# A change to a kernel

A Trainium2 kernel in raw Bass. Each change is traced through the code before it is run; then its result is given, and at the end why.

## The inputs

From the reference program:

~~~python
D_MODEL = 1024
BATCH = 1
SEQ = 128
DEPTH = 2
DEC_BATCH = 1
DEC_SEQ = 512
PAST_LEN = 128
GRID_W = 64
HEAD_DIM = 64
ROPE_BASE = 10000.0
Q_BLOCK = 128
NORM_EPS = 1e-6
NEG_INF = -1e30
DA_HEADS = 4
DA_QK = 32
DA_V = 2 * DA_QK
NA_HEADS = 4
NA_WIN_R = 8
NA_WIN_C = 16
NA_QCOLS = 16
NA_KCOLS = 2 * NA_WIN_C
SW_HEADS = 4
SW_KV_HEADS = 2
SW_WINDOW = 128
SW_BLOCK = SW_WINDOW
MLA_HEADS = 4
MLA_Q_RANK = 256
MLA_KV_RANK = 128
MLA_NOPE = 64
MLA_ROPE = 32
MLA_V = 64
N_BRANCH = 4
BRANCH_WIDTH = D_MODEL // 4
N_EXPERTS = 16
EC_CAPACITY = 2
D_EXPERT = 1024
IN_SIZES = (
    DA_HEADS * 2 * DA_QK, DA_HEADS * 2 * DA_QK, DA_HEADS * DA_V,
    NA_HEADS * HEAD_DIM, NA_HEADS * HEAD_DIM, NA_HEADS * HEAD_DIM,
    SW_HEADS * HEAD_DIM, SW_KV_HEADS * HEAD_DIM, SW_KV_HEADS * HEAD_DIM,
    MLA_Q_RANK, MLA_KV_RANK, MLA_ROPE,
)
IN_DIM = sum(IN_SIZES)
kernel_name = "hybrid_diffusion_prefix_step"
~~~

The reference program's inputs, by name, type and shape:

~~~text
x_prompt: float32 [1, 128, 1024]
x_sample: float32 [1, 512, 1024]
cache_diff_k: float32 [1, 2, 128, 4, 64]
cache_diff_v: float32 [1, 2, 128, 4, 64]
cache_na_k: float32 [1, 2, 128, 4, 64]
cache_na_v: float32 [1, 2, 128, 4, 64]
cache_swa_k: float32 [1, 2, 128, 2, 64]
cache_swa_v: float32 [1, 2, 128, 2, 64]
cache_mla_ckv: float32 [1, 2, 128, 128]
cache_mla_kpe: float32 [1, 2, 128, 32]
c: float32 [1, 1024]
c_ctx: float32 [1024]
w_mod: float32 [2, 1024, 6144]
b_mod: float32 [2, 6144]
g_norm1: float32 [2, 1024]
g_norm2: float32 [2, 1024]
w_in: float32 [2, 1024, 2464]
da_lambda: float32 [2, 4, 32]
da_subln: float32 [2, 64]
na_rpb: float32 [2, 4, 15, 31]
sw_sink: float32 [2, 4]
mla_q_norm: float32 [2, 256]
mla_w_uq: float32 [2, 256, 384]
mla_kv_norm: float32 [2, 128]
mla_w_ukv: float32 [2, 128, 512]
w_gate: float32 [2, 1024, 4096]
w_branch: float32 [2, 4, 256, 1024]
w_out: float32 [2, 1024, 1024]
w_router: float32 [2, 1024, 16]
w_e_gate: float32 [2, 16, 1024, 1024]
w_e_up: float32 [2, 16, 1024, 1024]
w_e_down: float32 [2, 16, 1024, 1024]
g_final: float32 [1024]
~~~

## The kernel

This version passes the check below. Parts that the changes do not touch are left out, as marked.

~~~python
import math
from contextlib import ExitStack
import numpy as np
import concourse.bass as bass
from concourse import mybir
F32 = mybir.dt.float32
F32R = mybir.dt.float32r
U32 = mybir.dt.uint32
ALU = mybir.AluOpType
ACT = mybir.ActivationFunctionType
AX = mybir.AxisListType
D, L, P = 1024, 2, 128
NS, NP = 512, 128
T = (NS + NP) // P
TS = NS // P
KD = D // P
GRID_W, HEADS, HD, DQK = 64, 4, 64, 32
NOPE, ROPE_D = 64, 32
DM_ = NOPE + ROPE_D
QR, KVR = 256, 128
NE, DE, CAP_S, CAP_P = 16, 1024, 64, 16
CAP = CAP_S + CAP_P
EPS = 1e-6
IN_DIM = 2464
AQ, AK, AV, BQ, BK, BV, CQ, CK, CV, DCQ, DCKV, DKPE = (
    0, 256, 512, 768, 1024, 1280, 1536, 1792, 1920, 2048, 2304, 2432)
DRQ = DKPE - NOPE
NEG = -1e30
LAM_INIT = [0.8 - 0.6 * math.exp(-0.3 * l) for l in range(L)]
NW = 512
KC = 2
NQ = KD // KC
RING = 8
HIGH = 4
WIN_N = [512, 512, 512, 512, IN_DIM - 2048]
N_MOD = 6 * D // NW
NG_IN, NG_GATE = 5, 8
CH_MOD = NQ * N_MOD * L
CH_IN, CH_GATE = NQ * NG_IN, (NQ + 1) * NG_GATE
CH_DENSE = CH_IN + CH_GATE + 2 * NQ
CH_EXP = 6 * NQ
CH_GATE0 = 2 * NQ
LOOPED = NE // 2 - 1
CH_LAYER = CH_DENSE + NE * CH_EXP
N_CHUNKS = CH_MOD + L * CH_LAYER
SIG = 6
O_COL = {"A": AQ, "B": BQ, "C": CQ, "D": DCQ}
O_BLOCKS = [AQ, AQ + 128, BQ, BQ + 128, CQ, CQ + 128, DCQ, DCQ + 128]
BLOCKS = [("D", 0), ("D", 1), ("D", 2), ("D", 3), ("A", 0), ("B", 0), ("A", 1), ("B", 1), ("C", 0), ("C", 1)]
# ... lines 50 to 72 left out
UNITS, N_PASS = plan_units()
N_UNIT = len(UNITS)
UNIT_OF = {p: i for i, u in enumerate(UNITS) for p in u["passes"]}
FIRST_UNIT = {bi: min(i for i, u in enumerate(UNITS) if u["bi"] == bi) for bi in range(len(BLOCKS))}
LAST_UNIT = {bi: max(i for i, u in enumerate(UNITS) if u["bi"] == bi) for bi in range(len(BLOCKS))}
SCALE = {"A": DQK ** -0.5, "B": HD ** -0.5, "C": HD ** -0.5, "D": DM_ ** -0.5}
PREP_AT = {}
for _bi in range(1, len(BLOCKS)):
    for _g in range(4):
        PREP_AT.setdefault(FIRST_UNIT[_bi - 1] + 1 + _g, []).append((_bi, _g))
A_UNITS = [i for i, u in enumerate(UNITS) if u["br"] == "A"]
B_UNITS = [i for i, u in enumerate(UNITS) if u["br"] == "B"]
N_C = sum(1 for u in UNITS if u["br"] == "C")
C_BEFORE = [sum(1 for u in UNITS[:i] if u["br"] == "C") for i in range(N_UNIT + 1)]
ADDS = [sum(1 for r in range(q) if r // T % 4) for q in range(8 * T + 1)]
A_BEFORE = [sum(1 for a in A_UNITS if a < i) for i in range(N_UNIT + 1)]
TAIL_BEFORE = [sum(1 for u in UNITS[:i] if len(u["kb"]) > 4) for i in range(N_UNIT + 1)]
def segments(u):
    out, col = [], 0
    runs = [(0, 1)] if u["kb"][0] == 0 else []
    rest = [k for k in u["kb"] if k]
    runs.append((rest[0], len(rest)))
    for k0, n in runs:
        a, w = k0 * P, n * P
        while w:
            s = min(w, NW - col % NW)
            out.append((col, a, s))
            col, a, w = col + s, a + s, w - s
    return out
def chunk_no(l, c):
    return CH_MOD + l * CH_LAYER + c
def width_of(g):
    c = (g - CH_MOD) % CH_LAYER
    return WIN_N[-1] if CH_MOD <= g < N_CHUNKS and CH_IN - NQ <= c < CH_IN else NW
def by_pool(g):
    l, c = divmod(g - CH_MOD, CH_LAYER)
    return g >= CH_MOD and g % 4 == 3 and (c >= CH_DENSE or (c < HIGH and l > 0))
LOW_POOL = [sum(map(by_pool, range(g + 1))) for g in range(N_CHUNKS + HIGH)]
LOW_DVE = [g + 1 - LOW_POOL[g] for g in range(N_CHUNKS + HIGH)]
def hybrid_step(nc, x_prompt, x_sample, cache_diff_k, cache_diff_v, cache_na_k, cache_na_v, cache_swa_k,
                cache_swa_v, cache_mla_ckv, cache_mla_kpe, c, c_ctx, w_mod, b_mod, g_norm1, g_norm2, w_in,
                da_lambda, da_subln, na_rpb, sw_sink, mla_q_norm, mla_w_uq, mla_kv_norm, mla_w_ukv, w_gate,
                w_branch, w_out, w_router, w_e_gate, w_e_up, w_e_down, g_final,
                k_ident, k_rope, k_mask_na, k_mask_sw,
                y_prompt, y_sample, new_diff_k, new_diff_v, new_na_k, new_na_v, new_swa_k, new_swa_v,
                new_mla_ckv, new_mla_kpe):
    ctx = ExitStack()
    with ctx:
        def sb(name, shape, dt=F32):
            return ctx.enter_context(nc.sbuf_tensor(name, shape, dt))
        def sem(name):
            return ctx.enter_context(nc.semaphore(name))
        x_dram = nc.dram_tensor("x_resid", (T * P, D), F32, kind="Internal").ap()
        xn_dram = nc.dram_tensor("x_normed", (T * P, D), F32, kind="Internal").ap()
        mod_dram = nc.dram_tensor("mod_rows", (L, 2, 6 * D), F32, kind="Internal").ap()
        rpb_dram = nc.dram_tensor("rpb_padded", (L, HEADS * 15, 127), F32, kind="Internal").ap()
        def over(name, shape, base, first):
            return nc.alloc_sbuf_tensor_at(name, shape, F32R, offset=(base + 31) // 32 * 32 + 4 * first)
        ring_at = nc.sbuf_base
        ring = sb("ring", [P, RING, KC, NW])
        low = over("low", [P, RING, KC, NW], ring_at, 0)
        high = sb("high", [P, HIGH, KC, NW], F32R)
        hT = [sb("hT_high", [P, KD, T * P], F32R), sb("hT_low", [P, KD, T * P], F32R)]
        WORK_N = T * IN_DIM
        work_at = nc.sbuf_base
        work = sb("work", [P, WORK_N])
        ATT_N = 2 * KD * T * P
        att_at = nc.sbuf_base
        att = sb("att", [P, ATT_N])
        u = work[:, :].rearrange("p (m n) -> p m n", m=T)
        merged = work[:, 0:T * D].rearrange("p (m n) -> p m n", m=T)
# ... lines 144 to 216 left out
        ps = [ctx.enter_context(nc.psum_tensor(f"bank{i}", [P, 1024], F32)) for i in range(4)]
        def bank(i, a=0, b=NW):
            return ps[i // 2][:, NW * (i % 2) + a:NW * (i % 2) + b]
        const_in = sem("const_in")
        ring_full = [sem(f"ring_full{i}") for i in range(RING)]
        ring_used = sem("ring_used")
        high_done, low_dve, low_pool = sem("high_done"), sem("low_dve"), sem("low_pool")
# ... lines 224 to 269 left out
        N_CONST = 6 + 2 * L
        N_SMALL = 18
        N_KV = 8
        BUF = 2
        def tok_in(l, m):
            if l == 0:
                return x_sample[0, m * P:(m + 1) * P, :] if m < TS else x_prompt[0]
            return x_dram[m * P:(m + 1) * P, :]
        def xn_of(q):
            return xn_att if q % 2 and q < 2 * L else xn_work
        def xn_store(l, m):
            return 16 * ((3 if m % 2 == 0 else 2) * l + m // 2 + 1)
        def w_chunk(w, n0, width, kq):
            return w.rearrange("(k p) n -> p k n", p=P)[:, kq * KC:(kq + 1) * KC, n0:n0 + width]
        def three(out, lhs, rhs_high, rhs_low, start, stop):
            nc.tensor.matmul(out, lhs[0], rhs_high, start=start, stop=False)
            nc.tensor.matmul(out, lhs[0], rhs_low, start=False, stop=False)
            return nc.tensor.matmul(out, lhs[1], rhs_high, start=False, stop=stop)
        def u_counts(l, g):
            return 13 * l + g // 2 + 1, 12 * l + (g + 1) // 2
        def k_src(br, b, kb):
            if br == "A":
                return c_ka[:, 128 * b:128 * b + 128] if kb == 0 else u[:, kb - 1, AK + 128 * b:AK + 128 * b + 128]
            if br == "B":
                return c_kb[:, 128 * b:128 * b + 128] if kb == 0 else u[:, kb - 1, BK + 128 * b:BK + 128 * b + 128]
            return c_kc[:, :] if kb == 0 else u[:, kb - 1, CK:CK + 128]
        def v_src(un, kb):
            h = un["head"]
            if un["br"] == "D":
                return vmla[:, kb, 64 * h:64 * h + 64]
            if un["br"] == "C":
                h = h // 2
            cv, off = {"A": (c_va, AV), "B": (c_vb, BV), "C": (c_vc, CV)}[un["br"]]
            return cv[:, 64 * h:64 * h + 64] if kb == 0 else u[:, kb - 1, off + 64 * h:off + 64 * h + 64]
        def gain_col(l, w, k, m):
            a = ((l * 2 + w) * KD + k) * 2 + (1 if m < TS else 0)
            return amod[:, a:a + 1]
        def shift_col(l, w, k, m):
            a = ((l * 6 + 3 * w) * KD + k) * 2 + (1 if m < TS else 0)
            return modcol[:, a:a + 1]
        block = ctx.enter_context(nc.Block())
        @block.sync
        def _(sp):
            sp.dma_start(ident[:, :], k_ident).then_inc(const_in, 16)
            with nc.allow_non_contiguous_dma("columns of small vectors"):
                sp.dma_start(cT[:, 0, :], c_ctx.rearrange("(k p) -> p k", p=P)).then_inc(const_in, 16)
                sp.dma_start(cT[:, 1, :], c[0].rearrange("(k p) -> p k", p=P)).then_inc(const_in, 16)
                for w, g in ((0, g_norm1), (1, g_norm2)):
                    for l in range(L):
                        sp.dma_start(gn_col[:, 2 * l + w, :], g[l].rearrange("(k p) -> p k", p=P)).then_inc(const_in, 16)
            sp.dma_start(rope[:, :, :], k_rope.rearrange("(m p) n -> p m n", p=P)).then_inc(const_in, 16)
            sp.dma_start(mask_na[:, :], k_mask_na).then_inc(const_in, 16)
            sp.dma_start(mask_sw[:, :, :], k_mask_sw).then_inc(const_in, 16)
            def fill(slot, src, used, width=NW):
                if used is not None:
                    sp.wait_ge(ring_used, used)
                sp.dma_start(ring[:, slot, :, 0:width], src).then_inc(ring_full[slot], 16)
            for l in range(L):
                w3 = w_mod[l].rearrange("(k p) n -> p k n", p=P)
# ... lines 329 to 335 left out
            for l in range(L):
                if l:
                    sp.wait_ge(ot_tr, 2 * T * l)
                    sp.wait_ge(lg_full, l)
                    sp.wait_ge(on_ready, T * l)
                row = lambda a: a.rearrange("(a n) -> a n", a=1)
                small = [
# ... lines 343 to 352 left out
                for dst, src in small:
                    sp.dma_start(dst, src).then_inc(small_in, 16)
                if l:
                    sp.wait_ge(xe_tr, 2 * NE * (l - 1) + 2)
                for dst, src in [
                    (c_ka, cache_diff_k[0, l].rearrange("t h n -> t (h n)")),
# ... lines 359 to 363 left out
                    (c_ckv, cache_mla_ckv[0, l]),
                    (c_kpe[:, 0:64], cache_mla_ckv[0, l][:, 0:64]),
                    (c_kpe[:, 64:96], cache_mla_kpe[0, l]),
                ]:
                    sp.dma_start(dst, src).then_inc(small_in, 16)
                n = 0
                def cache_out():
                    sp.wait_ge(u_act, 13 * (l + 1))
                    sp.wait_ge(u_dve, 12 * (l + 1))
                    sp.wait_ge(cn_ready, T * (l + 1))
                    for dst, src in [(new_mla_ckv[0, l], u[:, T - 1, DCKV:DCKV + KVR]), (new_mla_kpe[0, l], u[:, T - 1, DKPE:DKPE + ROPE_D])] + [
                            (dst[0, l].rearrange("t h n -> t (h n)"), u[:, T - 1, c0:c0 + h * 64])
                            for dst, c0, h in ((new_diff_k, AK, HEADS), (new_diff_v, AV, HEADS), (new_na_k, BK, HEADS),
                                               (new_na_v, BV, HEADS), (new_swa_k, CK, 2), (new_swa_v, CV, 2))]:
                        sp.dma_start(dst, src).then_inc(kv_out, 16)
                def dense(w, n0, width=NW, chunks=NQ):
                    nonlocal n
                    for kq in range(chunks):
                        if n == CH_IN + RING:
                            cache_out()
                        g = chunk_no(l, n)
                        fill(g % RING, w_chunk(w, n0, width, kq), g - RING + 1, width)
                        n += 1
                for j in range(NG_IN):
                    dense(w_in[l], j * NW, WIN_N[j])
                for j in range(NG_GATE):
                    half, br = j // 4, j % 4
                    dense(w_gate[l], br * D + half * NW)
                    dense(w_branch[l, br], half * NW, chunks=1)
                for j in range(2):
                    dense(w_out[l], j * NW)
                g0 = chunk_no(l, CH_DENSE)
                def matrix(w, n, g, i):
                    for k in range(KD):
                        slot = (g + k) % RING
                        src = w[l].rearrange("e (k p) n -> p e k n", p=P)[:, bass.ds(n, 1), k:k + 1, :]
                        sp.wait_ge(ring_used, i * (2 * CH_EXP) + (g + k - RING + 1))
                        sp.dma_start(ring[:, slot, :, :].rearrange("p h n -> p (h n)"),
                                     src.rearrange("p e k n -> p (e k n)")).then_inc(ring_full[slot], 16)
                def expert(e, i, last=False):
                    g = g0 + CH_GATE0 + e * CH_EXP
                    matrix(w_e_up, i * 2 + e, g, i)
                    if not last:
                        matrix(w_e_gate, i * 2 + (e + 1), g + 2 * NQ, i)
                    matrix(w_e_down, i * 2 + e, g + (2 if last else 4) * NQ, i)
                matrix(w_e_gate, 0, g0, 0)
                with sp.Fori(0, LOOPED) as i:
                    expert(0, i)
                    expert(1, i)
                expert(0, LOOPED)
                expert(1, LOOPED, last=True)
            for j in range(HIGH):
                g = N_CHUNKS + j
                fill(g % RING, w_chunk(w_e_down[L - 1, NE - 1], 0, NW, j), g - RING + 1)
        @block.tensor
        def _(pe):
            mm, tr = nc.tensor.matmul, nc.tensor.transpose
            def split_done(g, i=None):
                s, n = (low_pool, LOW_POOL[g]) if by_pool(g) else (low_dve, LOW_DVE[g])
                if i is None:
                    pe.wait_ge(s, n)
                else:
                    pe.wait_ge(s, i * (2 * CH_EXP // 4 * (1 if by_pool(g) else 3)) + n)
            def turn4(dst, src, done):
                for k in range(4):
                    ins = tr(dst(k), src(k), ident[:, :])
                ins.then_inc(done, 1)
            pe.wait_ge(const_in, 16 * N_CONST)
            pe.wait_ge(cs_ready, 4)
            pe.sem_inc(mod_tr, BUF - 1)
            def cols(j, row):
                pe.wait_ge(mod_row, row + BUF)
                pe.wait_ge(mod_col, row + (BUF - 1))
                pe.sem_inc(pe_held, 1)
                for b in range(4):
                    ins = tr(bank(2 + j, 2 * b, 2 * b + 2), modrow[:, j, b * P:(b + 1) * P], ident[0:2, 0:2])
                ins.then_inc(mod_tr, 1)
            for l in range(L):
                with pe.Fori(0, N_MOD // 2) as i:
                    def rows(j):
                        for kq in range(NQ):
                            c = NQ * j + kq
                            pe.wait_ge(low_dve, i * (2 * NQ) + (l * NQ * N_MOD + c + 1))
                            for k in range(KC):
                                kk = kq * KC + k
                                ins = three(bank(j)[0:2, :], [t[:, kk, :] for t in csT], high[:, c % HIGH, k, :], low[:, c % RING, k, :],
                                            kk == 0, kk == KD - 1)
                            ins.then_inc(ring_used, 1)
                    for j in range(2):
                        rows(j)
# ... lines 454 to 456 left out
            for l in range(L):
                q1, q2 = 2 * l, 2 * l + 1
                def norm_turn(q, m, banks):
                    t = T * q + m
                    pe.wait_ge(xn_ready, t + 1)
                    if m >= 2:
                        pe.wait_ge(norm_low, 2 * (t - 1))
                    for half in range(2):
                        b = banks + 2 * (m % 2) + half
                        turn4(lambda k: bank(b, k * P, (k + 1) * P),
                              lambda k: xn_of(q)[:, m % 2, (4 * half + k) * P:(4 * half + k + 1) * P], norm_tr)
# ... lines 468 to 470 left out
                def w_in_part(n, m, kq):
                    q, g = T * n + m, chunk_no(l, NQ * n + kq)
                    for k in range(KC):
                        kk = kq * KC + k
                        ins = three(bank(q % 8, 0, WIN_N[n]), [t[:, kk, m * P:(m + 1) * P] for t in hT],
                                    high[:, g % HIGH, k, 0:WIN_N[n]], low[:, g % RING, k, 0:WIN_N[n]], kk == 0, kk == KD - 1)
                    if kq == NQ - 1 and m < T - 1:
                        ins.then_inc(u_full, 1)
                    if m == T - 1:
                        ins.then_inc(ring_used, 1)
                norm_turn(q1, 0, 4)
                for m in range(T):
# ... lines 483 to 551 left out
                def scores(ui):
                    un = UNITS[ui]
                    if ui == FIRST_UNIT[un["bi"]]:
                        pe.wait_ge(prep_ev, 4 * len(BLOCKS) * l + 4 * (un["bi"] + 1))
                    for (r0, rn), p in zip(un["rows"], un["passes"]):
                        if p >= 2:
                            pe.wait_ge(p_ready, N_PASS * l + p - 1)
                        b = un["bi"] % 2
                        for col, a, w in segments(un):
                            ins = mm(ps[p % 2][:, col:col + w], qT[r0:r0 + rn, b, un["m"] * P:(un["m"] + 1) * P],
                                     kT[r0:r0 + rn, b, a:a + w], start=True, stop=True)
                        ins.then_inc(s_full, 1)
                def turn(ui):
                    un = UNITS[ui]
                    if un["br"] == "A":
                        pe.wait_ge(w_ready, len(A_UNITS) * l + A_BEFORE[ui] + 1)
                    else:
                        pe.wait_ge(p_ready, N_PASS * l + un["passes"][0] + 1)
                    if ui:
                        pe.wait_ge(t_act, N_UNIT * l + ui)
                        pe.wait_ge(t_dve, TAIL_BEFORE[N_UNIT] * l + TAIL_BEFORE[ui])
                    for i in range(len(un["kb"])):
                        ins = tr(ps[2][:, i * P:(i + 1) * P], prob[:, un["passes"][0] % 4, i * P:(i + 1) * P], ident[:, :])
                    ins.then_inc(t_full, 1)
                def values(ui):
                    un = UNITS[ui]
                    pe.wait_ge(t_act, N_UNIT * l + ui + 1)
                    pe.wait_ge(t_dve, TAIL_BEFORE[N_UNIT] * l + TAIL_BEFORE[ui + 1])
                    if ui:
                        pe.wait_ge(o_ev, N_UNIT * l + ui)
                    for i, kb in enumerate(un["kb"]):
                        ins = mm(bank(6, 0, HD), probT[:, ui % 2, i * P:(i + 1) * P], v_src(un, kb),
                                 start=(i == 0), stop=(i == len(un["kb"]) - 1))
                    ins.then_inc(o_full, 1)
# ... lines 586 to 605 left out
                for j in range(NG_GATE):
                    for kq in range(NQ + 1):
                        g = chunk_no(l, CH_IN + (NQ + 1) * j + kq)
                        split_done(g)
                        for m in range(T):
# ... lines 611 to 625 left out
                            if m < T - 1 and kq == NQ:
                                ins.then_inc(b_full, 1)
                        ins.then_inc(ring_used, 1)
                pe.wait_ge(g_mul, NG_GATE * T * (l + 1))
                for m in range(T):
# ... lines 631 to 636 left out
                def w_out_part(half, m, kq):
                    g = chunk_no(l, CH_DENSE - 2 * NQ + NQ * half + kq)
                    for k in range(KC):
                        kk = kq * KC + k
                        ins = three(bank((T * half + m) % 8), [t[:, kk, m * P:(m + 1) * P] for t in mergedT],
                                    high[:, g % HIGH, k, :], low[:, g % RING, k, :], kk == 0, kk == KD - 1)
                    if kq == NQ - 1 and m < T - 1:
                        ins.then_inc(wo_full, 1)
                    if m == T - 1:
                        ins.then_inc(ring_used, 1)
                for kq in range(NQ):
                    split_done(chunk_no(l, CH_DENSE - 2 * NQ + kq))
# ... lines 649 to 679 left out
                def rows_turn(b, fills):
                    pe.wait_ge(xe_in[b], fills)
                    for half in range(2):
                        for k in range(4):
                            kk = 4 * half + k
                            ins = tr(bank(6 + half, k * CAP, (k + 1) * CAP), xe[0:CAP, b, kk * P:(kk + 1) * P], ident[0:CAP, 0:CAP])
                        ins.then_inc(xe_tr, 1)
# ... lines 687 to 689 left out
                def matrix(g, i, first, stat, before=()):
                    for k in range(KD):
                        for at, step in before:
                            if at == k:
                                step()
                        split_done(g + k, i)
                        for half in range(2):
                            ins = three(bank(first + half)[0:CAP, :], stat(k), high[:, (g + k) % HIGH, half, :],
                                        low[:, (g + k) % RING, half, :], k == 0, k == KD - 1)
                        ins.then_inc(ring_used, 1)
                def expert(e, i, last=False):
                    g = g0 + CH_GATE0 + e * CH_EXP
                    n_exp = i * 2 + (NE * l + e)
                    def turn_next():
                        rows_turn(1 - e, i * 16 + 16 * (NE // 2 * l + (1 if e == 0 else 2)))
                    def turn_hid():
                        for half in range(2):
                            pe.wait_ge(hid_ready, n_exp * 2 + (half + 1 + BUF))
                            for k in range(4):
                                kk = 4 * half + k
                                ins = tr(bank(6 + half, k * CAP, (k + 1) * CAP), hid[0:CAP, kk * P:(kk + 1) * P], ident[0:CAP, 0:CAP])
                            ins.then_inc(hid_tr, 1)
                    def silu_read(half):
                        return lambda: pe.wait_ge(silu_ready, n_exp * 2 + (half + 1))
                    def hid_in(half):
                        return lambda: pe.wait_ge(hidT_low, n_exp * 2 + (half + 1))
                    rows_of = lambda b: lambda kk: [t[:, b, kk, :] for t in xeT]
                    matrix(g, i, 2, rows_of(e), [] if last else [(2, turn_next)])
                    if not last:
                        pe.wait_ge(xe_ready, n_exp * 2 + 4)
                        matrix(g + 2 * NQ, i, 0, rows_of(1 - e), [(0, silu_read(1)), (NQ, turn_hid)])
                    else:
                        turn_hid()
                    pe.wait_ge(y_ready, n_exp + 1)
                    matrix(g + (2 if last else 4) * NQ, i, 4, lambda kk: [t[:, kk, :] for t in hidT], [(0, hid_in(0)), (4, hid_in(1))])
                pe.wait_ge(xe_ready, 2 * NE * l + 2)
                matrix(g0, 0, 0, lambda kk: [t[:, 0, kk, :] for t in xeT])
                with pe.Fori(0, LOOPED) as i:
                    expert(0, i)
                    expert(1, i)
                expert(0, LOOPED)
                expert(1, LOOPED, last=True)
        @block.scalar
        def _(act):
            A = nc.scalar.activation
            def split_high(g, i=None):
                if i is None:
                    act.wait_ge(ring_full[g % RING], 16 * (g // RING + 1))
                    if g >= HIGH:
                        act.wait_ge(ring_used, g - HIGH + 1)
                else:
                    act.wait_ge(ring_full[g % RING], i * (16 * 2 * CH_EXP // RING) + 16 * (g // RING + 1))
                    act.wait_ge(ring_used, i * (2 * CH_EXP) + (g - HIGH + 1))
                w = width_of(g)
                A(high[:, g % HIGH, :, 0:w], ring[:, g % RING, :, 0:w], ACT.Copy).then_inc(high_done, 1)
            def high_part(dst, src, done):
                return A(dst, src.rearrange("p (k n) -> p k n", k=4), ACT.Copy).then_inc(done, 1)
            act.wait_ge(const_in, 16 * N_CONST)
            for b in range(2):
                act.sem_inc(mod_out[b], 16)
            for g in range(2):
                A(csf[:, :, g], cT[:, g, :], ACT.Silu).then_inc(cs_ready, 1)
            act.wait_ge(cs_ready, 2)
            A(csT[0][:, :, :], csf[:, :, :], ACT.Copy).then_inc(cs_ready, 1)
            for g in range(HIGH):
                split_high(g)
            for l in range(L):
                with act.Fori(0, N_MOD // 2) as i:
                    for j in range(2):
                        act.wait_ge(mod_row, i * 2 + (l * N_MOD + j - 1 + BUF))
                        act.dma_start(bm[:, j, :], b_mod[l:l + 1, bass.ds((i * 2 + j) * NW, NW)].broadcast_to([2, NW])).then_inc(bm_full[j], 16)
                        for kq in range(NQ):
                            g = l * NQ * N_MOD + NQ * j + kq + HIGH
                            act.wait_ge(ring_full[g % RING], i * 16 + 16 * (g // RING + 1))
                            act.wait_ge(ring_used, i * (2 * NQ) + (g - HIGH + 1))
                            A(high[:, g % HIGH, :, :], ring[:, g % RING, :, :], ACT.Copy).then_inc(high_done, 1)
                        act.wait_ge(mod_row, i * 2 + (l * N_MOD + j + 1 + BUF))
                        act.dma_start(mod_dram[l][:, bass.ds((i * 2 + j) * NW, NW)], modrow[:, j, :]).then_inc(mod_out[j], 16)
            act.wait_ge(amod_ready, 2 * L)
            for l in range(L):
                q1, q2 = 2 * l, 2 * l + 1
                def std(q, m):
                    t = T * q + m
                    act.wait_ge(var_ready, t + 1)
                    A(sd[:, m:m + 1], var[:, m:m + 1], ACT.Sqrt).then_inc(sd_ready, 1)
                def modulate(q, m, banks):
                    t = T * q + m
                    for half in range(2):
                        act.wait_ge(norm_tr, 2 * t + half + 1)
                        b = banks + 2 * (m % 2) + half
                        for k in range(4):
                            kk = 4 * half + k
                            ins = A(bank(b, k * P, (k + 1) * P), bank(b, k * P, (k + 1) * P), ACT.Identity,
                                    bias=shift_col(l, q % 2, kk, m), scale=gain_col(l, q % 2, kk, m))
                        ins.then_inc(mod_done, 1)
                        act.wait_ge(mod_done, 2 * t + half + 1)
                        high_part(hT[0][:, 4 * half:4 * half + 4, m * P:(m + 1) * P], bank(b), norm_high)
# ... lines 787 to 791 left out
                for n in range(NG_IN):
                    for kq in range(NQ):
                        g = chunk_no(l, NQ * n + kq)
                        if kq == NQ - 1:
                            for m in range(T):
                                q = T * n + m
                                if q % 2 == 0:
                                    if m < T - 1:
                                        act.wait_ge(u_full, (T - 1) * (NG_IN * l + n) + m + 1)
                                    else:
                                        act.wait_ge(ring_used, g + 1)
                                    A(u[:, m, n * NW:n * NW + WIN_N[n]], bank(q % 8, 0, WIN_N[n]), ACT.Copy).then_inc(u_act, 1)
                        split_high(g + HIGH)
# ... lines 805 to 868 left out
                for j in range(NG_GATE):
                    for kq in range(NQ + 1):
                        g = chunk_no(l, CH_IN + (NQ + 1) * j + kq)
                        if kq == NQ - 1:
                            for m in range(T):
# ... lines 874 to 876 left out
                                else:
                                    act.wait_ge(ring_used, g + 1)
                                if q >= SIG:
                                    act.wait_ge(g_mul, NG_GATE * T * l + q - SIG + 1)
# ... lines 881 to 899 left out
                def rows_high(b, mods):
                    for half in range(2):
                        act.wait_ge(xe_mod, mods + (half + 1))
                        high_part(xeT[0][:, b, 4 * half:4 * half + 4, :], bank(6 + half, 0, 4 * CAP), xe_high)
                def silu(half, n, used):
                    act.wait_ge(ring_used, used)
                    act.wait_ge(hid_ready, n * 2 + BUF)
                    A(sil[0:CAP, half, :], bank(half)[0:CAP, :], ACT.Silu).then_inc(silu_ready, 1)
                def expert(e, i, last=False):
                    n_exp = i * 2 + (NE * l + e)
                    for j in range((4 if last else 6) * NQ):
                        g = g0 + CH_GATE0 + e * CH_EXP + j
                        if j == 4 and not last:
                            rows_high(1 - e, n_exp * 2 + 2)
                        if j == 4 * NQ and not last:
                            for half in range(2):
                                silu(half, n_exp + 1, i * (2 * CH_EXP) + g)
                        if j == (2 * NQ if last else 3 * NQ + 1):
                            for half in range(2):
                                act.wait_ge(hid_tr, n_exp * 2 + (half + 1))
                                high_part(hidT[0][:, 4 * half:4 * half + 4, :], bank(6 + half, 0, 4 * CAP), hidT_high)
                        split_high(g + HIGH, i)
# ... lines 922 to 935 left out
        def _(dve):
            V = nc.vector
            steps = [0]
            def then(ins):
                steps[0] += 1
                ins.then_inc(dve_step, 1)
                dve.wait_ge(dve_step, steps[0])
            def split_low(g):
                if by_pool(g):
                    return
                dve.wait_ge(high_done, g + 1)
                w = width_of(g)
                V.tensor_tensor(low[:, g % RING, :, 0:w], ring[:, g % RING, :, 0:w], high[:, g % HIGH, :, 0:w].bitcast(F32),
                                ALU.subtract).then_inc(low_dve, 1)
            def low_part(dst, src, top, done):
                V.tensor_tensor(dst, src.rearrange("p (k n) -> p k n", k=4), top.bitcast(F32), ALU.subtract).then_inc(done, 1)
            def backwards(ap):
                dims = [list(d) for d in ap.ap]
                step, n = dims[-1]
                return bass.AP(ap.tensor, ap.offset + step * (n - 1), dims[:-1] + [[-step, n]])
            def rope_tile(X, cos, sin, tmp, heads, q):
                t = tmp.rearrange("p (h a j q) -> p h a j q", h=heads, a=2, j=2)
                for j in range(2):
                    s = sin.rearrange("p (o a j q) -> p o a j q", o=1, a=2, j=2)[:, :, :, j, :].broadcast_to([P, heads, 2, q])
                    then(V.tensor_tensor(t[:, :, :, j, :], X[:, :, :, 1 - j, :], s, ALU.mult))
                flat = X.rearrange("p h a j q -> p h (a j q)")
                cc = cos.rearrange("p (o n) -> p o n", o=1).broadcast_to([P, heads, 4 * q])
                then(V.tensor_tensor(flat, flat, cc, ALU.mult))
                return V.tensor_tensor(flat, flat, tmp.rearrange("p (h n) -> p h n", h=heads), ALU.add)
# ... lines 965 to 975 left out
            for l in range(L):
                with dve.Fori(0, N_MOD // 2) as i:
                    for j in range(2):
                        q0 = l * N_MOD + j
                        for kq in range(NQ):
                            g = l * NQ * N_MOD + NQ * j + kq + HIGH
                            dve.wait_ge(high_done, i * (2 * NQ) + (g + 1))
                            V.tensor_tensor(low[:, g % RING, :, :], ring[:, g % RING, :, :], high[:, g % HIGH, :, :].bitcast(F32),
                                            ALU.subtract).then_inc(low_dve, 1)
                        dve.wait_ge(ring_used, i * (2 * NQ) + (NQ * q0 + NQ))
                        dve.wait_ge(bm_full[j], i * 16 + 16 * (l * (N_MOD // 2) + 1))
                        dve.wait_ge(mod_tr, i * 2 + (q0 - 1 + BUF))
                        dve.wait_ge(mod_out[j], i * 16 + 16 * (l * (N_MOD // 2) + 1))
                        V.tensor_tensor(modrow[:, j, :], bank(j)[0:2, :], bm[:, j, :], ALU.add).then_inc(mod_row, 1)
                        dve.wait_ge(mod_tr, i * 2 + (q0 + BUF))
                        V.tensor_copy(modcol_all[:, bass.ds(i * 16 + q0 * 8, 8)], bank(3 - j, 0, 8)).then_inc(mod_col, 1)
            dve.wait_ge(mod_tr, L * N_MOD + BUF)
            V.tensor_copy(modcol[:, (L * N_MOD - 1) * 8:L * N_MOD * 8], bank(3, 0, 8)).then_inc(mod_col, 1)
# ... lines 994 to 1003 left out
            def stats(q, m, last=False):
# ... lines 1005 to 1018 left out
                else:
                    V.tensor_scalar(xn_of(q)[:, m % 2, :], xt[:, m, :], rstd[:, m:m + 1], None, ALU.mult).then_inc(xn_ready, 1)
            def norm_lows(q, m, banks):
                t = T * q + m
                for half in range(2):
                    ks = slice(4 * half, 4 * half + 4)
                    dve.wait_ge(norm_high, 2 * t + half + 1)
                    low_part(hT[1][:, ks, m * P:(m + 1) * P], bank(banks + 2 * (m % 2) + half), hT[0][:, ks, m * P:(m + 1) * P], norm_low)
            for l in range(L):
# ... lines 1028 to 1034 left out
                for n in range(NG_IN):
                    for kq in range(NQ):
                        g = chunk_no(l, NQ * n + kq)
                        if kq == NQ - 1:
                            for m in range(T):
                                q = T * n + m
                                if q % 2:
                                    if m < T - 1:
                                        dve.wait_ge(u_full, (T - 1) * (NG_IN * l + n) + m + 1)
                                    else:
                                        dve.wait_ge(ring_used, g + 1)
                                    V.tensor_copy(u[:, m, n * NW:n * NW + WIN_N[n]], bank(q % 8, 0, WIN_N[n])).then_inc(u_dve, 1)
                        split_low(g + HIGH)
# ... lines 1048 to 1056 left out
                for m in range(TS):
                    X = u[:, m, DKPE:DKPE + 32].rearrange("p (h a j q) -> p h a j q", h=1, a=2, j=2)
# ... lines 1059 to 1071 left out
                if l:
                    dve.wait_ge(pad_out, 16 * l)
                V.tensor_scalar(rpad[:, 48:79], backwards(rraw[:, :]), 1.0 / SCALE["B"], None, ALU.mult).then_inc(pad_ready, 1)
                for m in range(T):
                    dve.wait_ge(qm_full, T * l + m + 1)
# ... lines 1077 to 1080 left out
                    if m == T - 1:
                        V.tensor_copy(dst, src).then_inc(qm_ready, 1)
                        continue
                    then(V.tensor_copy(dst, src))
                    X = dst.rearrange("p (h n) -> p h n", h=HEADS)[:, :, NOPE:DM_].rearrange("p h (a j q) -> p h a j q", a=2, j=2)
# ... lines 1086 to 1090 left out
                def combine(v):
                    w = len(UNITS[v]["kb"]) * P
                    p1, p2 = UNITS[v]["passes"]
                    dve.wait_ge(p_ready, N_PASS * l + p2 + 1)
                    then(V.reciprocal(cmap[:, v % 4:v % 4 + 1], sm[:, p2 % 8:p2 % 8 + 1]))
                    then(V.scalar_tensor_tensor(out=cmap[:, v % 4:v % 4 + 1], in0=cmap[:, v % 4:v % 4 + 1], scalar=neglam,
                                                in1=sm[:, p1 % 8:p1 % 8 + 1], op0=ALU.mult, op1=ALU.mult))
                    V.scalar_tensor_tensor(out=prob[:, p1 % 4, 0:w], in0=prob[:, p2 % 4, 0:w], scalar=cmap[:, v % 4:v % 4 + 1],
                                           in1=prob[:, p1 % 4, 0:w], op0=ALU.mult, op1=ALU.add).then_inc(w_ready, 1)
                for ui in range(N_UNIT + 2):
                    if ui < N_UNIT:
# ... lines 1102 to 1109 left out
                        for p in un["passes"]:
# ... lines 1111 to 1113 left out
                            S = ps[p % 2]
# ... lines 1115 to 1128 left out
                            else:
                                V.tensor_scalar(negm[:, c8:c8 + 1], mx[:, c8:c8 + 1], -SCALE[br], None, ALU.mult).then_inc(s_max, 1)
                    if 1 <= ui <= N_UNIT:
                        v = ui - 1
# ... lines 1133 to 1141 left out
                    if ui >= 2:
# ... lines 1143 to 1151 left out
                        col = O_COL[un["br"]] + HD * un["head"]
                        V.tensor_scalar(u[:, un["m"], col:col + HD], bank(6, 0, HD), rinv[:, r:r + 1], None, ALU.mult).then_inc(o_ev, 1)
                dve.wait_ge(o_ev, N_UNIT * (l + 1))
                for m in range(T):
# ... lines 1156 to 1171 left out
                for j in range(NG_GATE):
                    half, br = divmod(j, 4)
                    for kq in range(NQ + 1):
                        g = chunk_no(l, CH_IN + (NQ + 1) * j + kq)
                        if kq == NQ:
                            for m in range(T):
# ... lines 1178 to 1181 left out
                                else:
                                    dve.wait_ge(ring_used, g + 1)
                                if br == 0:
                                    dst = merged[:, m, half * NW:(half + 1) * NW]
# ... lines 1186 to 1198 left out
                def residual(half, m, g):
                    cols = slice(half * NW, (half + 1) * NW)
                    if m < T - 1:
                        dve.wait_ge(wo_full, (T - 1) * (2 * l + half) + m + 1)
                    else:
                        dve.wait_ge(ring_used, g + 1)
                    dve.wait_ge(x_in[m], 16 * (q2 + 1))
                    then(V.tensor_tensor(sq[:, 0:NW], bank((T * half + m) % 8), gate1_b[:, 1 if m < TS else 0, cols], ALU.mult))
                    return V.tensor_tensor(xt[:, m, cols], xt[:, m, cols], sq[:, 0:NW], ALU.add)
# ... lines 1208 to 1246 left out
                then(V.tensor_copy(top_f[:, 0:CAP_S], top_i[:, 0:CAP_S]))
                V.tensor_scalar(top_f[:, CAP_S:CAP], top_i[:, CAP_S:CAP], float(NS), None, ALU.add).then_inc(top_ready, 1)
                dve.wait_ge(topT_tr, l + 1)
                then(V.tensor_copy(gateT[:, 0:NE], bank(3, 0, NE)[0:CAP, :]))
# ... lines 1251 to 1254 left out
                def exp_then(ins, count):
                    ins.then_inc(exp_step, 1)
                    dve.wait_ge(exp_step, count)
# ... lines 1258 to 1263 left out
                            def wide(t, o):
                                return t[:, o:o + 2 * KD].rearrange("p (k g) -> p k g", g=2)[:, ks, g:g + 1].broadcast_to([P, 4, c1 - c0])
# ... lines 1266 to 1272 left out
                def rows_low(b, highs):
                    for half in range(2):
                        ks = slice(4 * half, 4 * half + 4)
                        dve.wait_ge(xe_high, highs + (half + 1))
                        low_part(xeT[1][:, b, ks, :], bank(6 + half, 0, 4 * CAP), xeT[0][:, b, ks, :], xe_ready)
                def y_half(half, e, used):
                    dve.wait_ge(ring_used, used)
                    return V.scalar_tensor_tensor(out=ybuf[0:CAP, e, half * NW:(half + 1) * NW], in0=bank(4 + half)[0:CAP, :],
                                                  scalar=gate_c[:, e:e + 1], in1=gate2_b[0:CAP, half * NW:(half + 1) * NW],
                                                  op0=ALU.mult, op1=ALU.mult)
                g0 = chunk_no(l, CH_DENSE)
                def expert(e, i, last=False, gather=True):
                    n_exp = i * 2 + (NE * l + e)
                    down = (2 if last else 4) * NQ
                    for j in range(down + 2 * NQ):
                        g = g0 + CH_GATE0 + e * CH_EXP + j
                        if j == 3 and not last:
                            rows_mod(1 - e, n_exp * 2 + 2, n_exp * 2 + 2)
                        if j == 5 and not last:
                            rows_low(1 - e, n_exp * 2 + 2)
                        if j == 2 * NQ:
                            dve.wait_ge(ring_used, i * (2 * CH_EXP) + g)
                            for half in range(2):
                                dve.wait_ge(silu_ready, n_exp * 2 + (half + 1))
                                V.tensor_tensor(hid[0:CAP, half * NW:(half + 1) * NW], sil[0:CAP, half, :], bank(2 + half)[0:CAP, :], ALU.mult).then_inc(hid_ready, 1)
                        if j == 6 and gather:
                            V.tensor_copy(idx_g[:, e, 0:1], idxT[:, bass.ds(i * 2 + (e + 2), 1)]).then_inc(idx_ready, 1)
                        if j == 2 * NQ + 1:
                            dve.wait_ge(added, n_exp + (BUF - 1))
                            V.tensor_copy(gate_c[:, e:e + 1], gateT[:, bass.ds(i * 2 + e, 1)])
                            V.tensor_copy(idx_s[:, e, 0:1], idxT[:, bass.ds(i * 2 + e, 1)]).then_inc(gate_set, 1)
                        if j == (2 * NQ if last else 3 * NQ + 2):
                            for half in range(2):
                                ks = slice(4 * half, 4 * half + 4)
                                dve.wait_ge(hidT_high, n_exp * 2 + (half + 1))
                                low_part(hidT[1][:, ks, :], bank(6 + half, 0, 4 * CAP), hidT[0][:, ks, :], hidT_low)
                        if not by_pool(g + HIGH):
                            dve.wait_ge(high_done, i * (2 * CH_EXP) + (g + HIGH + 1))
                            V.tensor_tensor(low[:, (g + HIGH) % RING, :, :], ring[:, (g + HIGH) % RING, :, :],
                                            high[:, g % HIGH, :, :].bitcast(F32), ALU.subtract).then_inc(low_dve, 1)
                    dve.wait_ge(gate_set, n_exp + 1)
                    y_half(0, e, i * (2 * CH_EXP) + (g + 1))
                    y_half(1, e, i * (2 * CH_EXP) + (g + 1)).then_inc(y_ready, 1)
                rows_mod(0, 2 * NE * l, 2 * NE * l)
                rows_low(0, 2 * NE * l)
# ... lines 1318 to 1329 left out
        def _(pool):
            G = nc.gpsimd
            steps = [0]
            def then(ins):
                steps[0] += 1
                ins.then_inc(pool_step, 1)
                pool.wait_ge(pool_step, steps[0])
            def rope_tile(X, cos, sin, tmp, heads, q):
                t = tmp.rearrange("p (h a j q) -> p h a j q", h=heads, a=2, j=2)
                for j in range(2):
                    s = sin.rearrange("p (o a j q) -> p o a j q", o=1, a=2, j=2)[:, :, :, j, :].broadcast_to([P, heads, 2, q])
                    then(G.tensor_tensor(t[:, :, :, j, :], X[:, :, :, 1 - j, :], s, ALU.mult))
                flat = X.rearrange("p h a j q -> p h (a j q)")
                cc = cos.rearrange("p (o n) -> p o n", o=1).broadcast_to([P, heads, 4 * q])
                then(G.tensor_tensor(flat, flat, cc, ALU.mult))
                return G.tensor_tensor(flat, flat, tmp.rearrange("p (h n) -> p h n", h=heads), ALU.add)
# ... lines 1346 to 1349 left out
            for l in range(L):
# ... lines 1351 to 1356 left out
                for m in range(TS):
# ... lines 1358 to 1360 left out
                    for c0, heads, d4, t0 in ((AQ, 16, 8, 0), (CQ, 6, 16, 64)):
                        w = heads * 4 * d4
                        X = u[:, m, c0:c0 + w].rearrange("p (h a j q) -> p h a j q", h=heads, a=2, j=2)
# ... lines 1364 to 1371 left out
                for b in range(2):
# ... lines 1373 to 1375 left out
                    for h in range(2):
                        for r in range(2):
                            off = ((l * HEADS + 2 * b + h) * 15 + 1 - r) * 127
                            src = bass.AP(rpb_dram.tensor, off, [[1, GRID_W], [127, 14], [1, GRID_W]])
                            pool.dma_start(na_tab[64 * r:64 * r + 64, h, :].rearrange("p (j n) -> p j n", n=GRID_W), src).then_inc(natab_in, 16)
                n = 0
                for q in range(NG_GATE * T):
# ... lines 1383 to 1407 left out
                def gather(b, ready):
                    pool.wait_ge(idx_ready, ready)
                    pool.sem_inc(pool_held, 1)
                    pool.indirect_dma_start(out=xe[0:CAP, b, :], out_offset=None, in_=xn_dram,
                                            in_offset=bass.IndirectOffsetOnAxis(ap=idx_g[:, b, 0:1], axis=0)).then_inc(xe_in[b], 16)
                def split_low(g, i=None):
                    n = g + 1 if i is None else i * (2 * CH_EXP) + (g + 1)
                    pool.wait_ge(high_done, n)
                    G.tensor_tensor(low[:, g % RING, :, :], ring[:, g % RING, :, :], high[:, g % HIGH, :, :].bitcast(F32),
                                    ALU.subtract).then_inc(low_pool, 1)
                g0 = chunk_no(l, CH_DENSE) + HIGH - 1
                def expert(e, i, last=False, rows=True):
                    n_exp = i * 2 + (NE * l + e)
                    at = CH_GATE0 + e * CH_EXP
                    for j in range(2 * HIGH + HIGH, (4 if last else 6) * NQ + 1, HIGH):
                        split_low(g0 + at + j, i)
                        if j == 4 * HIGH and rows:
                            gather(e, i * 2 + (NE * l + e + 3))
                    pool.wait_ge(y_ready, n_exp + 2)
                    pool.sem_inc(pool_held, 1)
                    pool.indirect_dma_start(out=x_dram, out_offset=bass.IndirectOffsetOnAxis(ap=idx_s[:, e, 0:1], axis=0),
                                            in_=ybuf[0:CAP, e, :], in_offset=None, compute_op=ALU.add).then_inc(y_out, 16)
                    if not last:
                        for j in range(HIGH, 2 * HIGH + 1, HIGH):
                            split_low(g0 + at + CH_EXP + j, i)
                    pool.wait_ge(y_out, n_exp * 16 + 16)
                    pool.sem_inc(added, 1)
# ... lines 1435 to 1458 left out
_INS = ["x_prompt", "x_sample", "cache_diff_k", "cache_diff_v", "cache_na_k", "cache_na_v", "cache_swa_k",
# ... lines 1460 to 1462 left out
_OUTS = [(1, NP, D), (1, NS, D), (1, L, NP, 4, 64), (1, L, NP, 4, 64), (1, L, NP, 4, 64), (1, L, NP, 4, 64),
# ... lines 1464 to 1482 left out
    return np.eye(P, dtype=np.float32), rope, np.ascontiguousarray(np.concatenate([na, na], axis=0)[:, ::-1]), sw
def kernel(**inputs):
# ... lines 1485 to 1490 left out
    for name, a in given:
        arrays[f"in_{name}"] = a
        args.append(nc.dram_tensor(f"in_{name}", a.shape, mybir.dt.from_np(a.dtype), kind="ExternalInput").ap())
    for i, shape in enumerate(_OUTS):
        args.append(nc.dram_tensor(f"out_{i}", shape, F32, kind="ExternalOutput").ap())
# ... lines 1496 to 1499 left out
~~~

## The check

Each version is built for the chip and then run in the instruction-level simulator with its race detector on. The run must end, and the outputs must be finite and agree with the reference within bounds. A version can fail by a data race, a semaphore race, a deadlock, NaN or inf, wrong values, a read of memory that it has not written, or a refusal by the build. The simulator fills memory that was never written with NaN and refuses most reads of bytes that still belong to an earlier tile. The race detector takes semaphore waits and drains, with what follows from them, as order. Queue order serves between TensorE's matmuls and transposes, except in the row-tile case below; on another engine it does not order a compute instruction's write after an earlier compute instruction's read, whatever the distance. It also counts as data races, when nothing orders them, two engines on one PSUM bank and 32-partition quadrant, reads included; two matmuls from different row tiles of one tiling mode into one bank and quadrant; and two Pool instructions in which different Q7 cores both read or both write the same 16 partitions, the cores being counted from each operand's start partition. A wait on an engine's compute instruction covers its earlier compute instructions. Most reads of SBUF or PSUM bytes last written under another tensor's name are refused, padding included.

## Change 1, to the kernel above

~~~diff
--- before.py
+++ after.py
@@ -107,6 +107,17 @@
 def by_pool(g):
     l, c = divmod(g - CH_MOD, CH_LAYER)
     return g >= CH_MOD and g % 4 == 3 and (c >= CH_DENSE or (c < HIGH and l > 0))
+def fill_slot(g):
+    in_pairs = CH_MOD <= g < N_CHUNKS and (g - CH_MOD) % CH_LAYER >= CH_DENSE
+    return g % RING // 2 * 2 if in_pairs else g % RING
+def count_fills():
+    out, of_slot = [], [0] * RING
+    for g in range(N_CHUNKS + HIGH):
+        if fill_slot(g) == g % RING:
+            of_slot[g % RING] += 1
+        out.append(of_slot[fill_slot(g)])
+    return out
+FILLS = count_fills()
 LOW_POOL = [sum(map(by_pool, range(g + 1))) for g in range(N_CHUNKS + HIGH)]
 LOW_DVE = [g + 1 - LOW_POOL[g] for g in range(N_CHUNKS + HIGH)]
 def hybrid_step(nc, x_prompt, x_sample, cache_diff_k, cache_diff_v, cache_na_k, cache_na_v, cache_swa_k,
@@ -394,12 +405,12 @@
                     dense(w_out[l], j * NW)
                 g0 = chunk_no(l, CH_DENSE)
                 def matrix(w, n, g, i):
-                    for k in range(KD):
+                    for k in range(0, KD, 2):
                         slot = (g + k) % RING
-                        src = w[l].rearrange("e (k p) n -> p e k n", p=P)[:, bass.ds(n, 1), k:k + 1, :]
-                        sp.wait_ge(ring_used, i * (2 * CH_EXP) + (g + k - RING + 1))
-                        sp.dma_start(ring[:, slot, :, :].rearrange("p h n -> p (h n)"),
-                                     src.rearrange("p e k n -> p (e k n)")).then_inc(ring_full[slot], 16)
+                        src = w[l].rearrange("e (k p) n -> p e k n", p=P)[:, bass.ds(n, 1), k:k + 2, :]
+                        sp.wait_ge(ring_used, i * (2 * CH_EXP) + (g + k + 2 - RING))
+                        sp.dma_start(ring[:, slot:slot + 2, :, :].rearrange("p s h n -> p s (h n)"),
+                                     src.rearrange("p e k n -> p (e k) n")).then_inc(ring_full[slot], 16)
                 def expert(e, i, last=False):
                     g = g0 + CH_GATE0 + e * CH_EXP
                     matrix(w_e_up, i * 2 + e, g, i)
@@ -733,12 +744,15 @@
         def _(act):
             A = nc.scalar.activation
             def split_high(g, i=None):
+                if isinstance(i, int):
+                    g, i = g + i * (2 * CH_EXP), None
+                slot = fill_slot(g)
                 if i is None:
-                    act.wait_ge(ring_full[g % RING], 16 * (g // RING + 1))
+                    act.wait_ge(ring_full[slot], 16 * FILLS[g])
                     if g >= HIGH:
                         act.wait_ge(ring_used, g - HIGH + 1)
                 else:
-                    act.wait_ge(ring_full[g % RING], i * (16 * 2 * CH_EXP // RING) + 16 * (g // RING + 1))
+                    act.wait_ge(ring_full[slot], i * (16 * 2 * CH_EXP // RING) + 16 * FILLS[g])
                     act.wait_ge(ring_used, i * (2 * CH_EXP) + (g - HIGH + 1))
                 w = width_of(g)
                 A(high[:, g % HIGH, :, 0:w], ring[:, g % RING, :, 0:w], ACT.Copy).then_inc(high_done, 1)
~~~

### Trace

1. Hunks in order.
 - Module level: `fill_slot`, `count_fills` and the table `FILLS`, integers built from `CH_MOD`, `CH_LAYER`, `CH_DENSE`, `N_CHUNKS`, `HIGH`.
 - SP `matrix`: one DMA per two chunks, touching `ring[:, slot:slot + 2]`, the `ring_used` threshold and `ring_full[slot]` of the even slot only.
 - ACT `split_high`: an int `i` is folded into `g`; the waits use `ring_full[fill_slot(g)]` and `16 * FILLS[g]`.

2. Constants. NQ = 4, KD = 8, N_MOD = 12, so CH_MOD = 96. CH_IN = 20, CH_GATE = 40, CH_DENSE = 68, CH_EXP = 24, CH_LAYER = 452, N_CHUNKS = 1000, LOOPED = 7. Expert chunks are 164..547 in layer 0 and 616..999 in layer 1. Every name used by `count_fills` stands above it.

3. Can a pair straddle the ring's end? g0 is 164 (slot 4) or 616 (slot 0). The matrix offsets are multiples of 8 and k is 0, 2, 4, 6, so `slot` is one of 0, 2, 4, 6 and `slot + 2` is at most 8. The slice stays inside RING = 8.

4. DMA operands. The source slice is [128, 1, 2, 1024] and becomes [128, 2, 1024] through `(e k)`. Could merging e (count 1, step 1048576) with k (count 2, step 131072) be refused? The old `(e k n)` merged count-1 e and count-1 k into n of step 1, although k's step was 131072, not 1024. Size-1 dims therefore merge whatever their step, and the new form needs only that for e. The destination `p s h n -> p s (h n)` is [128, 2, 1024], and 2 × 512 = 1024 is contiguous. Shapes and fp32 dtypes match. The outermost dim is still 128 partitions, rows are 4 KiB, and the descriptor count is far below 65,535 per engine.

5. Is the data where PE expects it? Source block k goes to slot (g+k)%8 and block k+1 to the next slot. PE reads `high[:, (g + k) % HIGH, half, :]` for row block k and column half. Each 1024-wide row splits into h = 0, 1 of 512, so the layout is unchanged.

6. Does the new `ring_used` threshold free both slots? The pair (g+k, g+k+1) replaces g+k-8 and g+k-7. Finishing the later one needs a count of g+k-7+1 = g+k+2-8, which is the printed value. First pair of layer 0: 164 waits for 158, so 156 and 157 are consumed. A middle trip, i = 3, adds 144 to both sides. The last pair of layer 0 is 546, waiting for 540, so 538 and 539 are consumed. PE's `ring_used` follows its wait on the low split, which waited for `high_done`, so ACT's, DVE's and Pool's reads of the old bytes are ordered too.

7. Does `FILLS` match the real increments? An even slot gets one fill per eight chunks under either scheme: `FILLS[g]` = g//8 + 1. Slot 4: 4..156 give 20 fills and 164 is number 21. For 165 `fill_slot` is 4 and nothing is added, so `FILLS[165]` = 21, the DMA that brought it. Odd slot 5: chunks 5..157 give 20 fills, nothing during experts, and 549 is number 21. The old 549//8 + 1 = 69 would never arrive; the table gives 21.

8. Looped waits. ACT's base g in layer 0 runs from g0+12 = 176 to g0+59 = 223, all paired. One iteration is 48 chunks, six fills on each even semaphore, so the increment per trip is 96 = `16 * 2 * CH_EXP // RING`. At i = 6 the highest chunk is 164+59+288 = 511, still paired. The same ranges hold from 616.

9. Tail with int LOOPED. `expert(1, LOOPED, last=True)` reaches g0+8+24+15+4+336 = g0+387. In layer 0 that is 551, so 548..551 belong to the next dense part. Would a base-g table entry be wrong? It would, but folding first gives 548→slot 4, 549→slot 5, 550→6, 551→7, with counts 69, 21, 69, 21. Dense `fill` increments exactly `ring_full[g % RING]`. In layer 1 the end is 1003, and the table has 1004 entries. Chunks 1000..1003 are unpaired, as the final `fill` loop makes them.
 The fold adds 336, a multiple of 8 and 4, so ring and high slots stay. `width_of` sees c of 0..3 or an expert c, giving NW. The `ring_used` wait keeps its total. ACT's outer calls are in omitted lines; with i None, an int or a loop value the function holds.

10. The modulation loop still uses `16 * (g // RING + 1)`. Its chunks end at 99, before any pairing, so the slot and count are unchanged. The w_out calls for 164..167 go through `FILLS` with slots 4, 4, 6, 6, correct by step 7.

11. Semaphore race where pairing ends? ACT's wait for 541 uses `ring_full[4]` at the count of 540's pair. Fill 548 also increments that semaphore, once `ring_used` is 541. Could 548's +16 stand in for the pair's? PE's use of 540 follows ACT's wait for the full pair DMA, so the threshold was met before 548 was issued. The Trainium skill's DMA page warns about two in-flight DMAs sharing a semaphore; here the second is issued only after the first's full count was observed. Inside pairs the next fill waits for both members. On entry to pairing, 164 waits for 158, past 156. No different increment can meet the threshold first.

12. Can the longer lookahead deadlock? Pair (g, g+1) needs `ring_used` g-6. ACT's high split of g needs g-3, which comes later, so the fill is issued before its absence can block PE. At the layer boundary SP's `ot_tr`, `lg_full` and `xe_tr` waits are untouched and follow the last paired fill, while PE can drain the ring without further loads.

13. Other consumers of `ring_full`: the printed DVE and Pool splits wait on `high_done`, not on it. The odd member's ACT read is covered by the even semaphore's wait, since a full 16 means both slots landed. No buffer grows.

14. Weighing. No fault turned up. The riskiest new access is ACT's read of an odd slot with nothing on its own semaphore; `act.wait_ge(ring_full[slot], 16 * FILLS[g])` with the even slot closes it, and the int fold closes the 548..551 crossing. Remaining risk lies in the merged dynamic source pattern and the omitted ACT callers. The forecast is that the version passes.

Verdict before the run: it passes the check (chance of passing: 90 in 100).

### Result

The version passed the check. It also gave the right result on a Trainium2 chip.

## Why change 1 passed

A near version failed with a data race:

~~~text
RaceCondition: Single-core race (core 0)
READ(ring) without proper synchronization with prior op WRITE(ring) that updates ring_full5 to 336, but this READ only waited on ring_full5 >= 320. The prior op is SDMA packets on HWDGE queue of SP (qSPDynamicHW) engines 0,1,2,3,4,5,6,7,8,9,10,11,12,13,14,15 (#411 on engine 0).
Prior Instruction I-632 :  SP DMACopy wait:S[ring_used]>=542 out=[dt.float32@ring_set+5120:[[8192, 128], [512, 2], [1, 512]]] in=[dt.float32@in_w_in_set+3153920:[[2464, 128], [315392, 2], [1, 512]]] queue=qSPDynamicHW mode=Copy oob_is_err=True cce_op=AluOpType.bypass single_packet=False ant_dge_precooked=True  update:S[ring_full5]+=16
[cut]
~~~

From that version to this one:

~~~diff
--- before.py
+++ after.py
@@ -745,4 +745,6 @@
             A = nc.scalar.activation
             def split_high(g, i=None):
+                if isinstance(i, int):
+                    g, i = g + i * (2 * CH_EXP), None
                 slot = fill_slot(g)
                 if i is None:
~~~

The weak place is where pairing ends. The last expert is called with the int `LOOPED` = 7, and `split_high(g + HIGH, i)` runs past the experts into 548..551, which `fill` loads singly, each on its own `ring_full`. Without the fold, the table is read at the base chunk. For 549 that is 549 - 336 = 213, which is paired: `fill_slot(213)` = 4 and `FILLS[213]` = 27. The wait becomes `ring_full[4]` >= 672 + 432 = 1104 = 16 * 69, which is 548's fill, so nothing waits for 549's.

The near version's message fits exactly. The write goes to `ring_set+5120`, which is slot 5, with `wait:S[ring_used]>=542`, where 549 - 8 + 1 = 542. Its source offset 3153920 = (1024 + 256) * 2464 is layer 1's `w_in`, kq = 1. It raises `ring_full5` to 336 = 16 * 21, while the reader knew only 320, the 20 single fills up to 157. The reader is not named; likely it is ACT's copy of 549.

With `g, i = g + i * (2 * CH_EXP), None`, slot and count come from 549 itself: `ring_full[5]` >= 336. The rule comes from the code and the message, and the skill's DMA page agrees: only the full increment means that a DMA's data has all landed.

The trace in hindsight. Step 9 decided it: the base-g entry would be wrong, and folding first gives slots 4, 5, 6, 7 with counts 69, 21, 69, 21, which recount correctly. Step 7's 21 fills on slot 5 match the message's 336.

Step 12 is false in "longer lookahead": the first chunk of a pair now waits for `ring_used` g-6 where it waited for g-7, so the lookahead is one chunk shorter. Its deadlock conclusion still holds.

Steps 9 and 10 rest partly on left-out ACT callers, step 10 for 164..167. The pass settles for the simulator, and the right result on the chip for the chip, the doubts about the merged source pattern and those callers.

To carry over. When DMA completions are regrouped onto fewer semaphores for part of a ring, evaluate slot and count at the true chunk number wherever a prefetch crosses the end of that part, peeled trips of a loop included.
